# A change to a kernel

A Trainium2 kernel in raw Bass. Each change is traced through the code before it is run; then its result is given, and at the end why.

## The inputs

From the reference program:

~~~python
D_MODEL = 1024
BATCH = 1
SEQ = 256
DEPTH = 1
N_META = 16
EPS = 1e-6
MLA_HEADS = 8
Q_LORA = 384
KV_LORA = 256
QK_NOPE = 64
QK_ROPE = 32
V_DIM = 64
ROPE_BASE = 10000.0
Q_BLOCK = 128
LRU_WIDTH = D_MODEL
LRU_BLOCKS = 8
LRU_BW = LRU_WIDTH // LRU_BLOCKS
CONV_WIDTH = 4
LRU_C = 8.0
N_EXPERTS = 32
TOP_K = 4
D_FF = D_MODEL
SWIGLU_ALPHA = 1.702
SWIGLU_LIMIT = 7.0
EXPERT_BLOCK = 128
OFF_CQ = 0
OFF_CKV = OFF_CQ + Q_LORA
OFF_KR = OFF_CKV + KV_LORA
OFF_RX = OFF_KR + QK_ROPE
OFF_RG = OFF_RX + LRU_WIDTH
OFF_GATE = OFF_RG + LRU_WIDTH
D_IN = OFF_GATE + 2 * D_MODEL
kernel_name = 'hybrid_mla_rglru_moe_meta'
_drawn_inputs = setup_inputs
def setup_inputs(seed: int = 0) -> dict:
    key = jax.random.key(seed)
    ks = jax.random.split(key, 32)
    f32 = jnp.float32
    def nrm(k, shape, scale):
        return jax.random.normal(k, shape, f32) * scale
    def gain(k, shape):
        return 1.0 + 0.01 * jax.random.normal(k, shape, f32)
    L = DEPTH
    a0 = jax.random.uniform(ks[13], (L, LRU_WIDTH), f32, 0.9, 0.999)
    return {
        'x': nrm(ks[0], (BATCH, SEQ, D_MODEL), 1.0),
        'meta_tokens': nrm(ks[1], (N_META, D_MODEL), 1.0),
        'norm_mix_g': gain(ks[2], (L, D_MODEL)),
        'w_in': nrm(ks[3], (L, D_MODEL, D_IN), D_MODEL ** -0.5),
        'b_gate': nrm(ks[4], (L, 2 * D_MODEL), 0.02),
        'q_norm_g': gain(ks[5], (L, Q_LORA)),
        'w_uq': nrm(ks[6], (L, Q_LORA, MLA_HEADS * (QK_NOPE + QK_ROPE)), Q_LORA ** -0.5),
        'kv_norm_g': gain(ks[7], (L, KV_LORA)),
        'w_ukv': nrm(ks[8], (L, KV_LORA, MLA_HEADS * (QK_NOPE + V_DIM)), KV_LORA ** -0.5),
        'w_ao': nrm(ks[9], (L, MLA_HEADS * V_DIM, D_MODEL), (MLA_HEADS * V_DIM) ** -0.5),
        'conv_w': nrm(ks[10], (L, CONV_WIDTH, LRU_WIDTH), CONV_WIDTH ** -0.5),
        'conv_b': nrm(ks[11], (L, LRU_WIDTH), 0.02),
        'w_rg_a': nrm(ks[12], (L, LRU_BLOCKS, LRU_BW, LRU_BW), LRU_BW ** -0.5),
        'b_rg_a': nrm(ks[14], (L, LRU_WIDTH), 0.02),
        'w_rg_x': nrm(ks[15], (L, LRU_BLOCKS, LRU_BW, LRU_BW), LRU_BW ** -0.5),
        'b_rg_x': nrm(ks[16], (L, LRU_WIDTH), 0.02),
        'rg_lambda': jnp.log(a0) - jnp.log1p(-a0),
        'w_ro': nrm(ks[17], (L, LRU_WIDTH, D_MODEL), LRU_WIDTH ** -0.5),
        'w_out': nrm(ks[18], (L, D_MODEL, D_MODEL), D_MODEL ** -0.5),
        'norm_ffn_g': gain(ks[19], (L, D_MODEL)),
        'w_router': nrm(ks[20], (L, D_MODEL, N_EXPERTS), D_MODEL ** -0.5),
        'b_router': nrm(ks[21], (L, N_EXPERTS), 0.01),
        'w_up': nrm(ks[22], (L, N_EXPERTS, D_MODEL, 2 * D_FF), D_MODEL ** -0.5),
        'b_up': nrm(ks[23], (L, N_EXPERTS, 2 * D_FF), 0.02),
        'w_down': nrm(ks[24], (L, N_EXPERTS, D_FF, D_MODEL), D_FF ** -0.5),
        'b_down': nrm(ks[25], (L, N_EXPERTS, D_MODEL), 0.02),
        'norm_final_g': gain(ks[26], (D_MODEL,)),
    }
def setup_inputs(seed=0):
    import zlib
    import numpy as np
    out = dict(_drawn_inputs(seed))
    spreads = {}
    factors = {'b_gate': 3.245,
     'q_norm_g': 4.503,
     'kv_norm_g': 3.686,
     'b_rg_a': 33.802,
     'b_rg_x': 13.977,
     'b_up': 5.218,
     'b_down': 20.99,
     'norm_final_g': 176.431,
     'conv_b': 3.084,
     'norm_ffn_g': 3.097,
     'b_router': 4.33}
    for name, (base, spread) in spreads.items():
        noise = np.random.default_rng([zlib.crc32(name.encode()), seed]).standard_normal(out[name].shape)
        drawn = base * np.exp(spread * noise) if base else spread * noise
        out[name] = __import__('jax').numpy.asarray(drawn.astype(out[name].dtype))
    for name, factor in factors.items():
        out[name] = (out[name] * factor).astype(out[name].dtype)
    return out
~~~

## The kernel

This version passes the check below. Parts that the changes do not touch are left out, as marked.

~~~python
import math
from contextlib import ExitStack
import numpy as np
import concourse.bass as bass
from concourse import mybir
F32 = mybir.dt.float32
I32 = mybir.dt.int32
ALU = mybir.AluOpType
ACT = mybir.ActivationFunctionType
AX_X = mybir.AxisListType.X
P = 128
D = 1024
N_META = 16
SEQ = 256
T = SEQ + N_META
# ... lines 16 to 23 left out
E = 32
TOP_K = 4
F = 1024
# ... lines 27 to 31 left out
OFF_RG = OFF_RX + D
OFF_GATE = OFF_RG + D
KT = D // P
QT = Q_LORA // P
KVT = KV_LORA // P
TT = SEQ // P
# ... lines 38 to 42 left out
CAP = 64
BLOCKS = SEQ // CAP
UNROLL = 4
GROUPS = E // UNROLL
# ... lines 47 to 49 left out
NCOL = E * BLOCKS + UNROLL
VEC_ROWS = [("norm_mix_g", 8), ("q_norm_g", 3), ("kv_norm_g", 2), ("b_gate", 16), ("conv_w", 32),
# ... lines 52 to 58 left out
CA = {}
_n = 0
for _name, _w in (("ones", 128), ("ident", 128), ("mask", 272), ("rot", 32), ("cos", T), ("sin", T)):
# ... lines 62 to 64 left out
CB = {}
_n = 0
for _name, _w in (("upper", 128), ("slot_id", 128), ("pick", NCOL), ("block_base", NCOL)):
# ... lines 68 to 70 left out
def constants():
# ... lines 72 to 86 left out
    b[:, slice(*CB["upper"])] = np.triu(np.ones((P, P), np.float32), 1)
    b[:, slice(*CB["slot_id"])] = np.arange(P) % CAP
    n = np.arange(NCOL)
    b[:2 * E, slice(*CB["pick"])] = (n[None, :] % E == np.arange(2 * E)[:, None] % E)
    b[:, slice(*CB["block_base"])] = CAP * (n // E)
    return a, b
def mixer_loads():
# ... lines 94 to 97 left out
    for p in range(5):
        loads += [("in", OFF_GATE + D + 256 * p, 256)] if p < 4 else []
# ... lines 100 to 106 left out
def load_width(kind, w):
    return {"in": KT * w, "ro": KT * w, "uq": QT * w, "ukv": KVT * w, "ao": 4 * w, "out": 2 * D, "gates": 4 * P}[kind]
# ... lines 109 to 120 left out
def layer(nc, x_in, xT_in, vec_in, ca_in, cb_in, w_mix,
          norm_ffn_g, w_router, b_router, w_exp, b_up, b_down, norm_final_g, out):
    with ExitStack() as ctx:
        def sb(name, shape, dt=F32):
            return ctx.enter_context(nc.sbuf_tensor(name, shape, dt))
        def sem(name):
            return ctx.enter_context(nc.semaphore(name))
        ring = sb("ring", [P, SLOTS, SLOT])
        X = sb("X", [P, TT, D])
# ... lines 130 to 134 left out
        ps = ctx.enter_context(nc.psum_tensor("ps", [P, 8, 512], F32))
        at = [0]
        def view(n, start=None):
            a = at[0] if start is None else start
            if start is None:
                at[0] += n
            assert a + n <= WORK, (a, n)
            return work[:, a:a + n]
        xnT = view(KT * T).rearrange("p (k t) -> p k t", k=KT)
# ... lines 144 to 147 left out
        cq = view(QT * SEQ).rearrange("p (k t) -> p k t", k=QT)
        ckv_at = at[0]
        ckv = view(KVT * T).rearrange("p (k t) -> p k t", k=KVT)
        oT = view(4 * SEQ).rearrange("p (k t) -> p k t", k=4)
        rg_at = at[0]
        rxp = view(2 * (T + 3)).rearrange("p (k t) -> p k t", k=2)
        xc = view(2 * T).rearrange("p (k t) -> p k t", k=2)
        tr = view(2 * T).rearrange("p (k t) -> p k t", k=2)
        ti = view(2 * T).rearrange("p (k t) -> p k t", k=2)
        av = view(2 * T).rearrange("p (k t) -> p k t", k=2)
        th = view(2 * T).rearrange("p (k t) -> p k t", k=2)
        xg = view(2 * SEQ).rearrange("p (k t) -> p k t", k=2)
        ug = view(2 * SEQ).rearrange("p (k t) -> p k t", k=2)
        gel_at = at[0]
        gel = view(KT * SEQ).rearrange("p (k t) -> p k t", k=KT)
        PT = view(2 * 384, cq_at).rearrange("p (b k q) -> p b k q", b=2, k=3)
        S = view(2 * T, ckv_at).rearrange("p (b t) -> p b t", b=2)
        xT = view(KT * T, rg_at).rearrange("p (k t) -> p k t", k=KT)
        sqq = view(QT * SEQ, rg_at + 4 * D - 768).rearrange("p (k t) -> p k t", k=QT)
        sqk = view(KVT * T, cq_at + 1312).rearrange("p (k t) -> p k t", k=KVT)
        rq = view(SEQ, rg_at + 1100)
        rk = view(T, rg_at + 1100 + SEQ)
# ... lines 170 to 176 stand in the diff
        xn2 = view(TT * D).rearrange("p (i d) -> p i d", i=TT)
        gfin = view(D)
        posm = view(TT * NCOL).rearrange("p (i n) -> p i n", i=TT)
        gate = view(TT * NCOL).rearrange("p (i n) -> p i n", i=TT)
        lg = view(TT * E).rearrange("p (i e) -> p i e", i=TT)
        selm = view(TT * E).rearrange("p (i e) -> p i e", i=TT)
        tmp = view(6 * E).rearrange("p (k e) -> p k e", k=6)
        assert at[0] <= q_at + HEADS * SEQ
        at[0] = q_at + HEADS * SEQ
        gffn = view(D)
        wr = view(KT * E).rearrange("p (k e) -> p k e", k=KT)
        brt = view(E)
        cb = view(NCB)
        bup = view(F)
        xeT = view(2 * KT * P).rearrange("p (b k t) -> p b k t", b=2, k=KT)
        assert at[0] <= ckv_at + KVT * T
        at[0] = ckv_at + KVT * T
        sel = view(2 * CAP).rearrange("p (b t) -> p b t", b=2)
        pick = view(TT * P).rearrange("p (i u t) -> p i u t", i=TT, u=2)
        gpick = view(TT * P).rearrange("p (i t) -> p i t", i=TT)
        gpickT = view(2 * TT * P).rearrange("p (b i t) -> p b i t", b=2, i=TT)
        hg = view(512)
# ... lines 199 to 207 left out
        sqf = view(TT * D, hT_at).rearrange("p (i d) -> p i d", i=TT)
        flag_i = sb("flag_i", [1, 1], I32)
        ident = ca[:, slice(*CA["ident"])]
        ones = ca[:, slice(*CA["ones"])]
# ... lines 212 to 216 left out
        slot_id = cb[:, slice(*CB["slot_id"])]
        pick_e = cb[:, slice(*CB["pick"])]
        block_base = cb[:, slice(*CB["block_base"])]
        def v(name, i):
            c = VEC_AT[name] + i
            return vec[:, c:c + 1]
# ... lines 223 to 236 left out
        epsc = col(1)
        mx = col(2)
        nmx = col(2)
        sm = col(2)
        rsm = col(2)
        ss2 = col(2)
        rs2 = col(2)
        top8 = col(16)
        nm1 = col(2)
        ngt = col(2)
        esum = col(2)
        cmax = col(2)
        ssf = col(2)
        ssh = col(4)
        rsf = col(2)
        slot_loaded = [sem(f"slot_loaded{s}") for s in range(SLOTS)]
        weights_used = sem("weights_used")
        const_in, vec_in_s, x_in_s = (
            sem(n) for n in ("const_in", "vec_in_s", "x_in_s"))
        xT_in_s = [sem(f"xT_in{c}") for c in range(4)]
        moe_in, bdn_in, gfin_in = (
            sem(n) for n in ("moe_in", "bdn_in", "gfin_in"))
        dve_chain = sem("dve_chain")
        softplus_in, sp_exp, hc_ready, consts_set = (
# ... lines 261 to 266 stand in the diff
        lora_std, lora_ready, krot_done, qrot_done, rope_ready = (
            sem(n) for n in ("lora_std", "lora_ready", "krot_done", "qrot_done", "rope_ready"))
        scores_done, scores_read, rowmax_ready, exp_done, probs_ready = (
            sem(n) for n in ("scores_done", "scores_read", "rowmax_ready", "exp_done", "probs_ready"))
        probsT_done, probsT_ready, attn_done, attn_ready = (
            sem(n) for n in ("probsT_done", "probsT_ready", "attn_done", "attn_ready"))
        conv_ready, gelu_arg, gelu_tanh, gelu_free, lru_tanh = (
            sem(n) for n in ("conv_ready", "gelu_arg", "gelu_tanh", "gelu_free", "lru_tanh"))
        lru_arg, lru_sqrt, recurrence_done = (
            sem(n) for n in ("lru_arg", "lru_sqrt", "recurrence_done"))
        branch_done, branch_read, out_done, h_half, h_sumsq = (
            sem(n) for n in ("branch_done", "branch_read", "out_done", "h_half", "h_sumsq"))
        h_var, h_std, xn2_ready = (
            sem(n) for n in ("h_var", "h_std", "xn2_ready"))
        wr_ready, hT_done, hT_ready, hT_ready2, logits_done = (
            sem(n) for n in ("wr_ready", "hT_done", "hT_ready", "hT_ready2", "logits_done"))
        mask_ready, gexp_done, pos_done, pos_done_read, gate_ready = (
            sem(n) for n in ("mask_ready", "gexp_done", "pos_done", "pos_done_read", "gate_ready"))
        gateT_done, flag_ready, pick_ready, route_ready = (
            sem(n) for n in ("gateT_done", "flag_ready", "pick_ready", "route_ready"))
        y_zeroed, gather_done, xeT_ready = (
            sem(n) for n in ("y_zeroed", "gather_done", "xeT_ready"))
        gpickT_done, gpickT_ready, hidden_read, glu_ready, sig_done = (
            sem(n) for n in ("gpickT_done", "gpickT_ready", "hidden_read", "glu_ready", "sig_done"))
        lin_ready, act_ready, actT_done, actT_ready, y_ready = (
            sem(n) for n in ("lin_ready", "act_ready", "actT_done", "actT_ready", "y_ready"))
        scat_done, scat_added = (
            sem(n) for n in ("scat_done", "scat_added"))
        last_scat, last_added, f_sumsq, f_var, f_std = (
            sem(n) for n in ("last_scat", "last_added", "f_sumsq", "f_var", "f_std"))
        fin_ready, out_stored = (
            sem(n) for n in ("fin_ready", "out_stored"))
# ... lines 299 to 322 left out
        def _(spe):
            for c in (0, 2):
                spe.dma_start(xT[:, 2 * c:2 * c + 2, :], xT_in[:, 2 * c:2 * c + 2, :]).then_inc(xT_in_s[c], 16)
# ... lines 326 to 355 left out
        def _(pool):
            pool.wait_ge(attn_ready, NU)
            pool.dma_start(gffn, norm_ffn_g[0:1, :].broadcast_to([P, D])).then_inc(moe_in, 16)
            pool.dma_start(wr, w_router[0].rearrange("(k p) e -> p k e", p=P)).then_inc(moe_in, 16)
            pool.dma_start(brt, b_router[0:1, :].broadcast_to([P, E])).then_inc(moe_in, 16)
            pool.dma_start(cb, cb_in[:, :]).then_inc(moe_in, 16)
            for b in range(2):
                pool.dma_start(bup[E * b:E * b + E, :], b_up[0, :, F * b:F * b + F]).then_inc(moe_in, 16)
            pool.wait_ge(y_zeroed, 1)
            for c in range(2):
                pool.dma_start(y[CAP * c:CAP * c + E, :], b_down[0, :, 512 * c:512 * c + 512]).then_inc(bdn_in, 16)
            pool.wait_ge(h_half, 2 * TT)
            pool.dma_start(gfin, norm_final_g.rearrange("(a d) -> a d", a=1).broadcast_to([P, D])).then_inc(gfin_in, 16)
        @block.tensor
        def _(pe):
# ... lines 371 to 381 left out
                return ring[:, slot_of(n), :].rearrange("p (k n) -> p k n", k=k)
            load_at = {}
            for n, (kind, a, w) in enumerate(LOADS):
                load_at[(kind, a)] = n
            def begin(job):
                n = JOB[job]
                if n >= 3:
                    pe.wait_ge(proj_read, n - 2)
                return n % 3
            def in_cols(c):
                for (kind, a), n in load_at.items():
                    if kind == "in" and a <= c < a + LOADS[n][2]:
                        return n, c - a, LOADS[n][2]
            def project(job, c, width, lo, hi, part=0, last=False):
                n, o, w = in_cols(c)
                wait_load(n)
                b = begin(job)
                wv = ring[:, slot_of(n), 0:KT * w].rearrange("p (k n) -> p k n", k=KT)
                for k in range(KT):
                    ins = nc.tensor.matmul(ps[part:part + width, b, 0:hi - lo], wv[:, k, o:o + width],
                                           xnT[:, k, lo:hi], start=(k == 0), stop=(k == KT - 1))
                    if k == 0:
                        settle(ins)
# ... lines 405 to 416 stand in the diff
                pe.wait_ge(xn_ready, k + 1)
                for i in range(2):
                    ins = nc.tensor.matmul(ps[:, i, 0:SEQ], wv[:, k, P * i:P * i + P], xnT[:, k, N_META:T],
                                           start=(k == 0), stop=(k == KT - 1))
                    if k == KT - 1:
                        ins.then_inc(proj_done, 1)
            owed[0] += 1
            project(("cq", 2), OFF_CQ + 2 * P, P, N_META, T)
            for i in range(KVT):
                project(("ckv", i), OFF_CKV + P * i, P, 0, T, last=(i == 0))
            project(("kr", 0), OFF_KR, ROPE, 0, T, part=NOPE, last=True)
            project(("rx", 0), OFF_RX, P, 0, T)
            project(("rx", 1), OFF_RX + P, P, 0, T, last=True)
            pe.wait_ge(const_in, 16)
            pe.wait_ge(lora_sq, 2)
            for k in range(QT):
                ins = nc.tensor.matmul(ps[:, 4, 0:SEQ], ones, sqq[:, k, :], start=(k == 0), stop=(k == QT - 1))
            ins.then_inc(lora_sum, 1)
            for k in range(KVT):
                ins = nc.tensor.matmul(ps[:, 5, 0:T], ones, sqk[:, k, :], start=(k == 0), stop=(k == KVT - 1))
            ins.then_inc(lora_sum, 1)
            pe.wait_ge(proj_read, JOB[("kr", 0)] + 1)
            nc.tensor.matmul(ps[NOPE:QD, 6, 0:T], rotm, kh[NOPE:QD, 0, :], start=True, stop=True).then_inc(krot_done, 1)
# ... lines 440 to 562 left out
            for p in range(4):
                for i in (2 * p, 2 * p + 1):
                    project(("gr", i), OFF_GATE + D + P * i, P, N_META, T, last=(i % 2 == 1))
# ... lines 566 to 593 left out
            def router(i):
                pe.wait_ge(hT_ready, i + 1)
                for k in range(KT):
                    if k == 4:
                        pe.wait_ge(hT_ready2, i + 1)
                    ins = nc.tensor.matmul(ps[:, i, 0:E], hT[:, i, k, :], wr[:, k, :], start=(k == 0), stop=(k == KT - 1))
                ins.then_inc(logits_done, 1)
            pe.wait_ge(proj_read, len(jobs))
            pe.wait_ge(branch_read, 15)
            for i in range(TT):
                for r in range(4):
                    n = load_at[("out", 2 * r)]
                    if i == 0:
                        wait_load(n)
                        if r == 3:
                            pe.wait_ge(branch_read, 16)
                    wv = wslot(n, 2)
                    for k in range(2):
                        for c in range(2):
                            ins = nc.tensor.matmul(ps[:, 2 * i + c, :], mT[:, 2 * r + k, P * i:P * i + P],
                                                   wv[:, k, 512 * c:512 * c + 512],
                                                   start=(r == 0 and k == 0), stop=(r == 3 and k == 1))
                            if i == 0 and k == 0 and c == 0:
                                settle(ins)
                    if i == 1:
                        ins.then_inc(weights_used, 1)
                        if r == 2:
                            turn_h(0)
                if i == 0:
                    ins.then_inc(out_done, 1)
            pe.wait_ge(wr_ready, 1)
# ... lines 625 to 637 stand in the diff
                        ins = nc.tensor.matmul(ps[:, 2 + h, P * j:P * j + P], xn2[:, i, P * (4 * h + j):P * (4 * h + j) + P],
                                               pick[:, i, :, :], start=(i == 0), stop=(i == TT - 1))
                ins.then_inc(gather_done, 1)
            def turn_route(bank, o):
# ... lines 642 to 652 stand in the diff
                    ins = nc.tensor.matmul(ps[:, 6 + c, :], gpickT[CAP * c:CAP * c + CAP, (u + 1) % 2, i, :],
                                           y[CAP * c:CAP * c + CAP, :], start=True, stop=True)
                ins.then_inc(scat_done, 1)
            pe.wait_ge(xn2_ready, TT)
            pe.wait_ge(pick_ready, 1)
            gather(0)
            gather(1)
            pe.wait_ge(gate_ready, 1)
            for i in range(TT):
# ... lines 662 to 670 stand in the diff
                    n = it * UNROLL + u
                    w0 = u * PER_EXPERT
                    def loaded(m):
                        s = (M0 + m) % SLOTS
                        before = sum(16 for q in range(s, M0, SLOTS))
                        pe.wait_ge(slot_loaded[s], it * (16 * UNROLL * PER_EXPERT // SLOTS) + (before + 16 * (m // SLOTS + 1)))
                        return s
                    for k in range(KT):
                        if u % 2 == 0 and k % 4 == 0:
                            pe.wait_ge(xeT_ready, n + (k // 4 + 1))
                        if k % SPAN == 0:
                            s = loaded(w0 + k)
                        for q in range(4):
                            c, b = q % 2, q // 2
                            ins = nc.tensor.matmul(ps[CAP * c:CAP * c + CAP, b, :], xeT[:, u // 2, k, CAP * (u % 2):CAP * (u % 2) + CAP],
                                                   ring[:, s + k % SPAN, 512 * q:512 * q + 512], start=False, stop=(k == KT - 1))
                        if k % SPAN == SPAN - 1:
                            ins.then_inc(weights_used, SPAN)
                        if k == 1:
                            pe.wait_ge(y_ready, n + 1)
                            scatter(u, 0, it)
                    if u % 2 == 0:
# ... lines 693 to 695 left out
                    pe.wait_ge(route_ready, n + 2)
                    pe.wait_ge(hidden_read, n + 1)
                    up_bias((u + 1) % 2)
# ... lines 699 to 706 left out
                    for t in range(4):
# ... lines 708 to 710 left out
                        for k in range(2):
                            f = 2 * t + k
                            g, j = f // 4, f % 4
                            for c in range(2):
                                ins = nc.tensor.matmul(ps[CAP * c:CAP * c + CAP, 5, :], actT[:, j, CAP * g:CAP * g + CAP],
# ... lines 716 to 721 left out
                experts(it)
            with pe.If(over > 0):
                with pe.Fori(1, BLOCKS) as j:
                    with pe.Fori(0, GROUPS) as i:
                        experts(j * GROUPS + i)
                pe.wait_ge(y_ready, BLOCKS * E + 1)
                pe.wait_ge(scat_added, TT * BLOCKS * E + 1)
            pe.wait_ge(y_ready, E + 1)
            pe.wait_ge(scat_added, TT * E + 1)
            for i in range(TT):
                for c in range(2):
                    nc.tensor.matmul(ps[:, (6 if i == 0 else 4) + c, :], gpickT[CAP * c:CAP * c + CAP, 1, i, :],
                                     y[CAP * c:CAP * c + CAP, :], start=True, stop=True).then_inc(last_scat, 1)
        @block.scalar
        def _(act):
            for c in (1, 3):
                act.dma_start(xT[:, 2 * c:2 * c + 2, :], xT_in[:, 2 * c:2 * c + 2, :]).then_inc(xT_in_s[c], 16)
            act.dma_start(vec[:, :], vec_in[:, :]).then_inc(vec_in_s, 16)
            act.dma_start(ca[:, P:], ca_in[:, P:]).then_inc(const_in, 16)
            act.wait_ge(consts_set, 1)
            nc.scalar.activation(dummy, dummy, ACT.Sqrt)
            for c in (0, 2):
# ... lines 744 to 750 stand in the diff
                n = JOB[job]
                kind, i = job
                b = n % 3
                act.wait_ge(proj_done, n + 1)
                if kind == "cq":
                    ins = nc.scalar.activation(cq[:, i, :], ps[:, b, 0:SEQ], ACT.Copy)
                elif kind == "ckv":
                    ins = nc.scalar.activation(ckv[:, i, :], ps[:, b, 0:T], ACT.Copy)
                elif kind == "kr":
                    ins = nc.scalar.activation(kh[NOPE:QD, 0, :], ps[NOPE:QD, b, 0:T], ACT.Copy)
                elif kind == "rx":
                    if i == 0:
                        act.wait_ge(xs_read, 1)
                    if i >= 2:
                        act.wait_ge(conv_ready, i - 1)
                    ins = nc.scalar.activation(rxp[:, i % 2, CONV - 1:], ps[:, b, 0:T], ACT.Copy)
                elif kind == "q":
                    ins = nc.scalar.activation(qh[0:QD, i, :], ps[0:QD, b, 0:SEQ], ACT.Copy)
                elif kind == "k":
                    nc.scalar.activation(kh[0:NOPE, 2 * i, :], ps[0:NOPE, b, 0:T], ACT.Copy)
                    ins = nc.scalar.activation(kh[0:NOPE, 2 * i + 1, :], ps[NOPE:P, b, 0:T], ACT.Copy)
                elif kind == "v":
# ... lines 773 to 779 left out
                elif kind == "ra":
                    if i >= 2:
                        act.wait_ge(recurrence_done, i // 2)
                    ins = nc.scalar.activation(tr[:, i % 2, :], ps[:, b, 0:T], ACT.Tanh, bias=hba[:, i:i + 1], scale=0.5)
                elif kind == "ri":
                    ins = nc.scalar.activation(ti[:, i % 2, :], ps[:, b, 0:T], ACT.Tanh, bias=hbx[:, i:i + 1], scale=0.5)
                elif kind == "gr":
# ... lines 787 to 790 left out
                    ins = nc.scalar.activation(ta[:, i % 4, :], ps[:, b, 0:SEQ], ACT.Tanh, bias=hbg[:, 8 + i:9 + i], scale=0.5)
                else:
                    act.wait_ge(branch_read, 4 + i + 1)
                    ins = nc.scalar.activation(ta[:, i % 4, :], ps[:, b, 0:SEQ], ACT.Tanh, bias=hbg[:, i:i + 1], scale=0.5)
# ... lines 795 to 813 left out
            def attention_exp(s):
# ... lines 815 to 818 left out
                nc.scalar.activation(S[:, s % 2, 0:nk(b)], S[:, s % 2, 0:nk(b)], ACT.Exp, bias=nmx[:, s % 2:s % 2 + 1],
                                     accum_out=sm[:, s % 2:s % 2 + 1]).then_inc(exp_done, 1)
            def gelu(p):
                act.wait_ge(gelu_arg, p + 1)
                nc.scalar.activation(ug, ug, ACT.Tanh, scale=GELU_C).then_inc(gelu_tanh, 1)
            def decay(p):
# ... lines 825 to 827 left out
                for k in range(2):
                    i = 2 * p + k
                    nc.scalar.activation(av[:, k, :], tr[:, k, :], ACT.Exp, bias=hc[:, i:i + 1], scale=hc[:, i:i + 1])
                    nc.scalar.activation(th[:, k, :], tr[:, k, :], ACT.Tanh, bias=nhc[:, i:i + 1],
                                         scale=nhc[:, i:i + 1])
                    ins = nc.scalar.activation(tr[:, k, :], tr[:, k, :], ACT.Exp, bias=hc2[:, i:i + 1],
                                               scale=hc2[:, i:i + 1])
                ins.then_inc(lru_tanh, 1)
            def input_scale(p):
                act.wait_ge(lru_arg, p + 1)
                nc.scalar.activation(th, th, ACT.Sqrt, scale=0.25).then_inc(lru_sqrt, 1)
            for job in jobs:
                read(job)
                if job == ("rx", 1):
                    act.wait_ge(lora_var, 2)
                    nc.scalar.activation(rq, rq, ACT.Sqrt).then_inc(lora_std, 1)
                    nc.scalar.activation(rk, rk, ACT.Sqrt).then_inc(lora_std, 1)
# ... lines 845 to 855 left out
            for i in range(TT):
# ... lines 857 to 867 left out
                nc.scalar.activation(rs2[:, i:i + 1], ss2[:, i:i + 1], ACT.Sqrt).then_inc(h_std, 1)
            act.wait_ge(mask_ready, 1)
            for i in range(TT):
                nc.scalar.activation(lg[:, i, :], lg[:, i, :], ACT.Exp, bias=nm1[:, i:i + 1]).then_inc(gexp_done, 1)
# ... lines 872 to 881 left out
            def experts(it):
                for u in range(UNROLL):
# ... lines 884 to 886 left out
                    nc.scalar.activation(sg, hg, ACT.Sigmoid, scale=ALPHA).then_inc(sig_done, 1)
# ... lines 888 to 900 left out
                experts(it)
            act.wait_ge(flag_ready, 1)
            over = act.value_load(flag_i[0:1, 0:1], min_val=0, max_val=1)
            with act.If(over > 0):
                with act.Fori(1, BLOCKS) as j:
                    with act.Fori(0, GROUPS) as i:
                        experts(j * GROUPS + i)
            nc.scalar.activation(rs2[:, 0:1], rs2[:, 0:1], ACT.Sqrt)
            for i in range(TT):
                for c in range(2):
                    act.wait_ge(last_added, 2 * i + c + 1)
                    nc.scalar.activation(sqf[:, i, 512 * c:512 * c + 512], X[:, i, 512 * c:512 * c + 512], ACT.Square,
                                         accum_out=ssh[:, 2 * i + c:2 * i + c + 1]).then_inc(f_sumsq, 1)
                act.wait_ge(f_var, i + 1)
                nc.scalar.activation(rsf[:, i:i + 1], ssf[:, i:i + 1], ACT.Sqrt).then_inc(f_std, 1)
        @block.vector
        def _(dve):
            chain = [0]
            def link(ins):
                chain[0] += 1
                ins.then_inc(dve_chain, 1)
                dve.wait_ge(dve_chain, chain[0])
            V = nc.vector
# ... lines 924 to 929 stand in the diff
                 .then_inc(xsq_dve, 1)
            dve.wait_ge(vec_in_s, 16)
# ... lines 932 to 940 stand in the diff
            V.tensor_scalar(hbx, vec[:, VEC_AT["b_rg_x"]:VEC_AT["b_rg_x"] + 8], 0.5, None, ALU.mult)
            V.tensor_scalar(hbg, vec[:, VEC_AT["b_gate"]:VEC_AT["b_gate"] + 16], 0.5, None, ALU.mult)
            link(V.tensor_scalar(sp[:, 8:16], lam, -1.0, None, ALU.mult))
            V.tensor_tensor(sp[:, 0:8], sp[:, 8:16], lam, ALU.max).then_inc(softplus_in, 1)
            dve.wait_ge(sp_exp, 1)
            link(V.tensor_scalar(sp[:, 16:24], sp[:, 0:8], 2.0, None, ALU.add))
            link(V.reciprocal(sp[:, 16:24], sp[:, 16:24]))
            link(V.tensor_tensor(sp[:, 16:24], sp[:, 0:8], sp[:, 16:24], ALU.mult))
            link(V.tensor_tensor(sp[:, 0:8], sp[:, 16:24], sp[:, 16:24], ALU.mult))
            link(V.tensor_scalar(sp[:, 24:32], sp[:, 0:8], 1.0 / 17, 1.0 / 15, ALU.mult, ALU.add))
            for d in (13, 11, 9, 7, 5, 3, 1):
                link(V.tensor_tensor(sp[:, 24:32], sp[:, 24:32], sp[:, 0:8], ALU.mult))
                link(V.tensor_scalar(sp[:, 24:32], sp[:, 24:32], 1.0 / d, None, ALU.add))
            link(V.tensor_tensor(sp[:, 24:32], sp[:, 24:32], sp[:, 16:24], ALU.mult))
            link(V.tensor_scalar(sp[:, 8:16], sp[:, 8:16], 0.0, None, ALU.max))
            link(V.scalar_tensor_tensor(out=sp[:, 24:32], in0=sp[:, 24:32], scalar=2.0, in1=sp[:, 8:16],
                                        op0=ALU.mult, op1=ALU.add))
            V.tensor_scalar(hc, sp[:, 24:32], -LRU_C / 2, None, ALU.mult)
            V.tensor_scalar(hc2, sp[:, 24:32], -LRU_C, None, ALU.mult)
            V.tensor_scalar(nhc, sp[:, 24:32], LRU_C / 2, None, ALU.mult).then_inc(hc_ready, 1)
            dve.wait_ge(xn_ready, KT)
            V.memset(rxp[:, :, 0:CONV - 1], 0.0).then_inc(xs_read, 1)
# ... lines 963 to 985 left out
            link(V.reciprocal(rq, rq))
# ... lines 987 to 990 left out
            link(V.reciprocal(rk, rk))
# ... lines 992 to 1040 left out
            def softmax_in(s):
# ... lines 1042 to 1051 left out
                link(V.tensor_reduce(mx[:, k:k + 1], S[:, k, 0:w], AX_X, ALU.max))
                V.tensor_scalar(nmx[:, k:k + 1], mx[:, k:k + 1], -1.0, None, ALU.mult).then_inc(rowmax_ready, 1)
            def softmax_out(s):
# ... lines 1055 to 1057 left out
                link(V.reciprocal(rsm[:, k:k + 1], sm[:, k:k + 1]))
# ... lines 1059 to 1085 left out
                    if i % 2 == 1:
                        recur(i // 2 - 1)
                    conv(i)
                if kind == "rg" and i % 2 == 1:
                    gelu_arg_of(i // 2)
                if kind == "ri" and i % 2 == 1:
                    recur_arg(i // 2)
                if job == ("gr", 1):
                    recur(3)
                if kind == "gr" and i % 2 == 1 and i > 1:
                    merge_rec(i - 3)
                    merge_rec(i - 2)
            merge_rec(KT - 2)
            merge_rec(KT - 1)
            for i in range(KT):
                merge_attn(i)
            def pick_tokens(n):
                at_slot = slot_id.rearrange("p (i u t) -> p i u t", i=1, u=2).broadcast_to([P, TT, 2, CAP])
                wanted = posm[:, :, bass.ds(n, 2)].rearrange("p i (u t) -> p i u t", t=1).broadcast_to([P, TT, 2, CAP])
                V.tensor_tensor(pick, at_slot, wanted, ALU.is_equal).then_inc(pick_ready, 1)
            def route(n, par):
                for i in range(TT):
                    V.tensor_scalar(gpick[:, i, :], slot_id, posm[:, i, bass.ds(n, 1)], gate[:, i, bass.ds(n, 1)],
# ... lines 1109 to 1119 stand in the diff
                                       op0=ALU.mult, op1=ALU.mult).then_inc(xn2_ready, 1)
            dve.wait_ge(x_in_s, 16 * TT)
            for i in range(TT):
                if i == 0:
                    dve.wait_ge(out_done, 1)
                else:
                    dve.wait_ge(weights_used, M0)
                for c in range(2):
                    xi = X[:, i, 512 * c:512 * c + 512]
                    ins = V.scalar_tensor_tensor(out=xi, in0=ps[:, 2 * i + c, :], scalar=0.5, in1=xi,
                                                 op0=ALU.mult, op1=ALU.add)
                    ins.then_inc(h_half, 1)
                if i == 0:
                    V.memset(y, 0.0).then_inc(y_zeroed, 1)
# ... lines 1134 to 1139 stand in the diff
                dve.wait_ge(hT_done, 2 * i + 2)
                V.tensor_copy(hT[:, i, 4:8, :], ps[:, 5 + 2 * i, :].rearrange("p (k t) -> p k t", k=4))\
                 .then_inc(hT_ready2, 1)
                if i == 1:
                    logits(0)
                    dve.wait_ge(h_sumsq, i + 1)
                    V.tensor_scalar(ss2[:, i:i + 1], ss2[:, i:i + 1], 1.0 / D, EPS, ALU.mult, ALU.add).then_inc(h_var, 1)
                dve.wait_ge(h_std, i + 1)
                link(V.reciprocal(rs2[:, i:i + 1], rs2[:, i:i + 1]))
                if i == 0:
                    normed(0)
            ins = logits(1)
            link(ins)
            V.tensor_scalar(nm1.rearrange("p (i k) -> p i k", k=1), t8[:, :, 0:1], -1.0, None, ALU.mult)
            k4 = t8[:, :, TOP_K - 1:TOP_K].broadcast_to([P, TT, E])
            gt, eq, rank = (tmp[:, 2 * q:2 * q + 2, :] for q in range(3))
            V.tensor_tensor(eq, lg, k4, ALU.is_equal)
            link(V.tensor_tensor(gt, lg, k4, ALU.is_gt))
            link(V.tensor_reduce(ngt, gt, AX_X, ALU.add))
            for i in range(TT):
                ins = V.tensor_tensor_scan(rank[:, i, :], ones[:, 0:E], eq[:, i, :], ngt[:, i:i + 1], ALU.mult, ALU.add)
            link(ins)
            link(V.scalar_tensor_tensor(out=eq, in0=rank, scalar=TOP_K + 0.5, in1=eq, op0=ALU.is_lt, op1=ALU.mult))
            V.tensor_tensor(selm, gt, eq, ALU.add).then_inc(mask_ready, 1)
            normed(1)
            dve.wait_ge(mask_ready, 1)
            dve.wait_ge(pos_done, 1)
            link(V.scalar_tensor_tensor(out=rank, in0=ps[:, 2, 0:TT * E].rearrange("p (i e) -> p i e", i=TT), scalar=1.0,
                                        in1=selm, op0=ALU.add, op1=ALU.mult))
            for j in range(BLOCKS + 1):
                w = min(E, NCOL - E * j)
                bb = block_base[:, E * j:E * j + w].rearrange("p (a n) -> p a n", a=1).broadcast_to([P, TT, w])
                ins = V.scalar_tensor_tensor(out=posm[:, :, E * j:E * j + w], in0=rank[:, :, 0:w], scalar=-1.0,
                                             in1=bb, op0=ALU.add, op1=ALU.subtract)
                if j == 0:
                    link(ins)
                    pick_tokens(0)
            dve.wait_ge(gexp_done, TT)
            link(V.tensor_tensor(lg, lg, selm, ALU.mult))
            link(V.tensor_reduce(esum, lg, AX_X, ALU.add))
            link(V.reciprocal(esum, esum))
            for i in range(TT):
                for j in range(BLOCKS + 1):
                    w = min(E, NCOL - E * j)
# ... lines 1184 to 1192 stand in the diff
            dve.sem_inc(scat_added, 1)
            def add_scattered(n, i):
                dve.wait_ge(scat_done, n * TT + (i + 1))
                xi = X[:, i, :].rearrange("p (c n) -> p c n", c=2)
                V.tensor_tensor(xi, ps[:, 6:8, :], xi, ALU.add).then_inc(scat_added, 1)
            def experts(it):
                for u in range(UNROLL):
                    n = it * UNROLL + u
                    if u % 2 == 0:
                        dve.wait_ge(gather_done, n + 2)
                        pick_tokens(n + 2)
                    dve.wait_ge(gpickT_done, n + 1)
                    route(n + 1, (u + 1) % 2)
                    add_scattered(n, 0)
                    dve.wait_ge(weights_used, n * PER_EXPERT + (M0 + KT))
                    V.tensor_scalar(hg, ps[:, 0, :], LIMIT, None, ALU.min).then_inc(glu_ready, 1)
                    V.tensor_scalar(hl, ps[:, 1, :], LIMIT, -LIMIT, ALU.min, ALU.max).then_inc(hidden_read, 1)
                    dve.wait_ge(hidden_read, n + 1)
                    V.scalar_tensor_tensor(out=hl, in0=hl, scalar=1.0, in1=hg, op0=ALU.add, op1=ALU.mult)\
                     .then_inc(lin_ready, 1)
                    dve.wait_ge(lin_ready, n + 1)
                    dve.wait_ge(sig_done, n + 1)
                    V.tensor_tensor(act_h, hl, sg, ALU.mult).then_inc(act_ready, 1)
# ... lines 1216 to 1228 left out
            def final_var(i):
                dve.wait_ge(f_sumsq, 2 * i + 2)
                link(V.tensor_tensor(ssf[:, i:i + 1], ssh[:, 2 * i:2 * i + 1], ssh[:, 2 * i + 1:2 * i + 2], ALU.add))
                V.tensor_scalar(ssf[:, i:i + 1], ssf[:, i:i + 1], 1.0 / D, EPS, ALU.mult, ALU.add).then_inc(f_var, 1)
            def final_norm(i):
                dve.wait_ge(f_std, i + 1)
                link(V.reciprocal(rsf[:, i:i + 1], rsf[:, i:i + 1]))
# ... lines 1236 to 1246 left out
_INS = ["x", "xT", "vec", "ca", "cb", "w_mix",
        "norm_ffn_g", "w_router", "b_router", "w_exp", "b_up", "b_down", "norm_final_g"]
def kernel(**inputs):
# ... lines 1250 to 1254 left out
    arrays["xT"] = np.ascontiguousarray(h0.T.reshape(KT, P, T).transpose(1, 0, 2))
    arrays["w_mix"] = pack_mixer(arrays)
    arrays["ca"], arrays["cb"] = constants()
    up = arrays.pop("w_up")[0].reshape(E, KT // SPAN, SPAN, P, 2 * F).transpose(0, 1, 3, 2, 4)
    down = arrays.pop("w_down")[0].reshape(E, 4 // SPAN, 2 * SPAN, P, D).transpose(0, 1, 3, 2, 4)
    arrays["w_exp"] = np.concatenate([up.reshape(E, KT // SPAN, P, SPAN * SLOT), down.reshape(E, 4 // SPAN, P, SPAN * SLOT)],
# ... lines 1261 to 1267 left out
    args.append(nc.dram_tensor("out_0_dram", (1, SEQ, D), F32, kind="ExternalOutput").ap())
# ... lines 1269 to 1271 left out
~~~

## The check

Each version is built for the chip and then run in the instruction-level simulator with its race detector on. The run must end, and the outputs must be finite and agree with the reference within bounds. A version can fail by a data race, a semaphore race, a deadlock, NaN or inf, wrong values, a read of memory that it has not written, or a refusal by the build. The simulator fills memory that was never written with NaN and refuses most reads of bytes that still belong to an earlier tile. The race detector takes semaphore waits and drains, with what follows from them, as order. Queue order serves between TensorE's matmuls and transposes, except in the row-tile case below; on another engine it does not order a compute instruction's write after an earlier compute instruction's read, whatever the distance. It also counts as data races, when nothing orders them, two engines on one PSUM bank and 32-partition quadrant, reads included; two matmuls from different row tiles of one tiling mode into one bank and quadrant; and two Pool instructions in which different Q7 cores both read or both write the same 16 partitions, the cores being counted from each operand's start partition. A wait on an engine's compute instruction covers its earlier compute instructions. Most reads of SBUF or PSUM bytes last written under another tensor's name are refused, padding included.

## Change 1, to the kernel above

~~~diff
--- before.py
+++ after.py
@@ -170,7 +170,8 @@
         ropeu = view(2 * SEQ, gel_at + 6 * SEQ).rearrange("p (k t) -> p k t", k=2)
         q_at = KT * T
         xsq = view(KT * T, q_at).rearrange("p (k t) -> p k t", k=KT)
-        rx_std = view(T, rg_at + KT * T)
+        rx_std = view(T // 4, rg_at + KT * T)
+        spread = view(P, rg_at + KT * T + T)
         mT = view(KT * SEQ, rg_at).rearrange("p (k t) -> p k t", k=KT)
         ta = view(4 * SEQ, rg_at + 2 * (T + 3) + 10 * T).rearrange("p (k t) -> p k t", k=4)
         at[0] = 0
@@ -261,6 +262,8 @@
             sem(n) for n in ("softplus_in", "sp_exp", "hc_ready", "consts_set"))
         xsq_act, xsq_dve, xsum_done, xstd_done, xn_ready = (
             sem(n) for n in ("xsq_act", "xsq_dve", "xsum_done", "xstd_done", "xn_ready"))
+        rstd_ready, rstd_done, sel0_ready, logits_read = (
+            sem(n) for n in ("rstd_ready", "rstd_done", "sel0_ready", "logits_read"))
         xs_read = sem("xs_read")
         proj_done, proj_read, lora_sq, lora_sum, lora_var = (
             sem(n) for n in ("proj_done", "proj_read", "lora_sq", "lora_sum", "lora_var"))
@@ -405,12 +408,24 @@
                 ins.then_inc(proj_done, 1)
                 if last:
                     owed[0] += 1
+            def keep_clock(bank, n):
+                for _ in range(n):
+                    nc.tensor.matmul(ps[:, bank, 0:P], ones, ones, start=True, stop=True)
             pe.wait_ge(consts_set, 1)
+            keep_clock(6, 9)
+            Q = T // 4
             for k in range(KT):
                 if k % 2 == 0:
                     pe.wait_ge((xsq_act, xsq_dve)[k // 2 % 2], k // 4 + 1)
-                ins = nc.tensor.matmul(ps[:, 7, 0:T], ones, xsq[:, k, :], start=(k == 0), stop=(k == KT - 1))
+                for q in range(4):
+                    ins = nc.tensor.matmul(ps[32 * q:32 * q + 32, 7, 0:Q], ones[:, 0:32], xsq[:, k, Q * q:Q * q + Q],
+                                           start=(k == 0), stop=(k == KT - 1))
             ins.then_inc(xsum_done, 1)
+            pe.wait_ge(rstd_ready, 1)
+            for q in range(4):
+                ins = nc.tensor.matmul(ps[:, 6, Q * q:Q * q + Q], spread[32 * q:32 * q + 32, :], rx_std[32 * q:32 * q + 32, :],
+                                       start=True, stop=True)
+            ins.then_inc(rstd_done, 1)
             wait_load(load_at[("in", 0)])
             wv = wslot(load_at[("in", 0)], KT)
             for k in range(KT):
@@ -625,13 +640,22 @@
             router(0)
             turn_h(1)
             router(1)
+            def up_bias(par):
+                for q in range(4):
+                    c, b = q % 2, q // 2
+                    nc.tensor.matmul(ps[CAP * c:CAP * c + CAP, b, :], sel[E * b:E * b + E, par, :],
+                                     bup[E * b:E * b + E, 512 * c:512 * c + 512], start=True, stop=False)
+            pe.wait_ge(sel0_ready, 1)
+            pe.wait_ge(logits_read, 1)
+            up_bias(0)
+            keep_clock(7, 4)
             pe.wait_ge(mask_ready, 1)
             nc.tensor.matmul(ps[:, 2, 0:E], upper, selm[:, 0, :], start=True, stop=True)
             nc.tensor.matmul(ps[:, 2, E:2 * E], ones, selm[:, 0, :], start=True, stop=False, skip_group_check=True)
             nc.tensor.matmul(ps[:, 2, E:2 * E], upper, selm[:, 1, :], start=False, stop=True, skip_group_check=True)\
               .then_inc(pos_done, 1)
-            nc.tensor.matmul(ps[:, 1, 64:64 + E], ones, selm[:, 0, :], start=True, stop=False)
-            nc.tensor.matmul(ps[:, 1, 64:64 + E], ones, selm[:, 1, :], start=False, stop=True).then_inc(pos_done, 1)
+            nc.tensor.matmul(ps[:, 5, 0:E], ones, selm[:, 0, :], start=True, stop=False)
+            nc.tensor.matmul(ps[:, 5, 0:E], ones, selm[:, 1, :], start=False, stop=True).then_inc(pos_done, 1)
             def gather(h):
                 for j in range(4):
                     for i in range(TT):
@@ -642,11 +666,6 @@
                 for i in range(TT):
                     ins = nc.tensor.transpose(ps[:, bank, o + P * i:o + P * i + P], gpick[:, i, :], ident)
                 ins.then_inc(gpickT_done, 1)
-            def up_bias(par):
-                for q in range(4):
-                    c, b = q % 2, q // 2
-                    nc.tensor.matmul(ps[CAP * c:CAP * c + CAP, b, :], sel[E * b:E * b + E, par, :],
-                                     bup[E * b:E * b + E, 512 * c:512 * c + 512], start=True, stop=False)
             def scatter(u, i, it):
                 pe.wait_ge(scat_added, (it * UNROLL + u) * TT + (i + 1))
                 for c in range(2):
@@ -662,9 +681,8 @@
                 ins = nc.tensor.transpose(ps[:, 4, P * i:P * i + P], gate[:, i, 0:P], ident)
             ins.then_inc(gateT_done, 1)
             pe.wait_ge(route_ready, 1)
+            pe.wait_ge(pos_done_read, 1)
             turn_route(5, 0)
-            pe.wait_ge(pos_done_read, 1)
-            up_bias(0)
             pe.wait_ge(bdn_in, 32)
             def experts(it):
                 for u in range(UNROLL):
@@ -744,7 +762,7 @@
                 act.wait_ge(xT_in_s[c], 16)
                 nc.scalar.activation(xsq[:, 2 * c:2 * c + 2, :], xT[:, 2 * c:2 * c + 2, :], ACT.Square).then_inc(xsq_act, 1)
             act.wait_ge(xsum_done, 1)
-            nc.scalar.activation(rx_std, ps[:, 7, 0:T], ACT.Sqrt, bias=epsc, scale=1.0 / D).then_inc(xstd_done, 1)
+            nc.scalar.activation(rx_std, ps[:, 7, 0:T // 4], ACT.Sqrt, bias=epsc, scale=1.0 / D).then_inc(xstd_done, 1)
             act.wait_ge(softplus_in, 1)
             nc.scalar.activation(sp[:, 0:8], sp[:, 0:8], ACT.Exp, scale=-1.0).then_inc(sp_exp, 1)
             def read(job):
@@ -924,6 +942,9 @@
             V.memset(dummy, 1.0)
             V.memset(epsc, EPS)
             V.memset(ones, 1.0).then_inc(consts_set, 1)
+            link(V.memset(spread, 0.0))
+            for q in range(4):
+                ins = V.memset(spread[32 * q:32 * q + 1, :], 1.0)
             for c in (1, 3):
                 dve.wait_ge(xT_in_s[c], 16)
                 V.tensor_tensor(xsq[:, 2 * c:2 * c + 2, :], xT[:, 2 * c:2 * c + 2, :], xT[:, 2 * c:2 * c + 2, :], ALU.mult)\
@@ -932,9 +953,10 @@
             dve.wait_ge(xstd_done, 1)
             for c in (0, 2):
                 dve.wait_ge(xT_in_s[c], 16)
-            link(V.reciprocal(rx_std, rx_std))
+            V.reciprocal(rx_std, rx_std).then_inc(rstd_ready, 1)
+            dve.wait_ge(rstd_done, 1)
             for k in range(KT):
-                V.scalar_tensor_tensor(out=xnT[:, k, :], in0=xT[:, k, :], scalar=v("norm_mix_g", k), in1=rx_std,
+                V.scalar_tensor_tensor(out=xnT[:, k, :], in0=xT[:, k, :], scalar=v("norm_mix_g", k), in1=ps[:, 6, 0:T],
                                        op0=ALU.mult, op1=ALU.mult).then_inc(xn_ready, 1)
             lam = vec[:, VEC_AT["rg_lambda"]:VEC_AT["rg_lambda"] + 8]
             V.tensor_scalar(hba, vec[:, VEC_AT["b_rg_a"]:VEC_AT["b_rg_a"] + 8], 0.5, None, ALU.mult)
@@ -1109,11 +1131,18 @@
                                     ALU.is_equal, ALU.mult)
                 V.tensor_scalar(sel[0:2 * E, par, :], ones[0:2 * E, 0:CAP], pick_e[0:2 * E, bass.ds(n, 1)], None, ALU.mult)\
                  .then_inc(route_ready, 1)
+            def route_first():
+                for i in range(TT):
+                    ins = V.tensor_scalar(gpick[:, i, :], slot_id, posm[:, i, 0:1], gate[:, i, 0:1],
+                                          ALU.is_equal, ALU.mult)
+                ins.then_inc(route_ready, 1)
             t8 = top8.rearrange("p (i k) -> p i k", i=TT)
             def logits(i):
                 dve.wait_ge(logits_done, i + 1)
                 link(V.scalar_tensor_tensor(out=lg[:, i, :], in0=ps[:, i, 0:E], scalar=rs2[:, i:i + 1], in1=brt,
                                             op0=ALU.mult, op1=ALU.add))
+                if i == 1:
+                    dve.sem_inc(logits_read, 1)
                 return V.max(t8[:, i, :], lg[:, i, :])
             def normed(i):
                 V.scalar_tensor_tensor(out=xn2[:, i, :], in0=X[:, i, :], scalar=rs2[:, i:i + 1], in1=gffn,
@@ -1134,6 +1163,8 @@
                     dve.wait_ge(moe_in, 16 * 6)
                     g8 = vec[:, VEC_AT["norm_ffn_g"]:VEC_AT["norm_ffn_g"] + KT].rearrange("p (k a) -> p k a", a=1)
                     V.tensor_tensor(wr, wr, g8.broadcast_to([P, KT, E]), ALU.mult).then_inc(wr_ready, 1)
+                    V.tensor_scalar(sel[0:2 * E, 0, :], ones[0:2 * E, 0:CAP], pick_e[0:2 * E, 0:1], None, ALU.mult)\
+                     .then_inc(sel0_ready, 1)
                 if i == 0:
                     dve.wait_ge(h_sumsq, i + 1)
                     V.tensor_scalar(ss2[:, i:i + 1], ss2[:, i:i + 1], 1.0 / D, EPS, ALU.mult, ALU.add).then_inc(h_var, 1)
@@ -1184,9 +1215,9 @@
                     ins = V.tensor_scalar(gate[:, i, E * j:E * j + w], lg[:, i, 0:w], esum[:, i:i + 1], None, ALU.mult)
             ins.then_inc(gate_ready, 1)
             dve.wait_ge(gate_ready, 1)
-            route(0, 0)
+            route_first()
             dve.wait_ge(pos_done, 2)
-            V.tensor_reduce(cmax[:, 0:1], ps[:, 1, 64:64 + E], AX_X, ALU.max).then_inc(pos_done_read, 1)
+            V.tensor_reduce(cmax[:, 0:1], ps[:, 5, 0:E], AX_X, ALU.max).then_inc(pos_done_read, 1)
             dve.wait_ge(pos_done_read, 1)
             link(V.tensor_scalar(cmax[:, 1:2], cmax[:, 0:1], CAP + 0.5, None, ALU.is_gt))
             V.tensor_copy(flag_i[0:1, 0:1], cmax[0:1, 1:2]).then_inc(flag_ready, 1)
~~~

### Trace

1. The diff, hunk by hunk.
- Views: `rx_std` shrinks to `T // 4` = 68 columns; new `spread`, 128 columns at `rg_at + KT*T + T`.
- Four new semaphores: `rstd_ready`, `rstd_done`, `sel0_ready`, `logits_read`.
- PE start: `keep_clock(6, 9)` into bank 6; the sum of squares becomes four column tiles `ps[32q:32q+32, 7, 0:68]`; four new matmuls from `spread[32q:32q+32]` and `rx_std[32q:32q+32]` into `ps[:, 6, 68q:68q+68]`.
- PE router: `up_bias(0)` (banks 0, 1) moves before `mask_ready`; `keep_clock(7, 4)`; the counts move from bank 1 to `ps[:, 5, 0:E]`.
- PE: the old `up_bias` definition is removed; `pos_done_read` is awaited before `turn_route(5, 0)`.
- ACT: Sqrt reads `ps[:, 7, 0:68]`.
- DVE: memsets of `spread`; the reciprocal increments `rstd_ready`; `xnT` takes `in1=ps[:, 6, 0:T]` after `rstd_done`.
- DVE: `route_first`, `logits_read`, the early `sel[:, 0]` write with `sel0_ready`; `cmax` reads bank 5.

2. Does `spread` collide with another view? `xT` covers `rg_at` to `rg_at+2176`. `rx_std` covers 2176 to 2244 and `spread` 2448 to 2576, both relative to `rg_at`. `rxp` is 550 long and `xc`, `tr`, `ti`, `av` are 544 each, so `av` covers 2182 to 2726. `av` is first written in `decay`, far behind `xn_ready`, which follows `rstd_done`. `sqq` starts at 4096 − 768 = 3328. No live overlap. All are views of `work`, so the tensor name does not change.

3. Is `spread` written before PE reads it? `link(V.memset(spread, 0.0))` orders the zero fill before the four one-partition memsets at partitions 0, 32, 64, 96. These carry no increment. PE waits `rstd_ready`, raised by the later DVE reciprocal, and a wait on an engine's compute instruction covers its earlier compute instructions. `pe.wait_ge(rstd_ready, 1)` closes it.

4. `keep_clock(6, 9)`: `ones` is written by `V.memset(ones, 1.0).then_inc(consts_set, 1)`, and PE waits `consts_set` first. These are full 128×128 matmuls into bank 6, which nobody reads at this point. Queue order holds between them.

5. The sum of squares. For k = 0, q = 0..3: outputs at partitions 0–31, 32–63, 64–95, 96–127 of bank 7, columns 0:68, moving operand `xsq[:, 0, 0:68]` up to `xsq[:, 0, 204:272]`. K is 128 from partition 0, so all four share one row tile and differ in column tile. Does one `start` wipe another group? The Trainium skill, "PSUM — Partial Sum Buffer", states that a first matmul clears bits only on the quadrants it writes, and that groups in different quadrants are independent. For k = 1..7 each quadrant accumulates; k = 7, q = 3 raises `xsum_done`. Quadrant q then holds the sums of tokens 68q to 68q+67. ACT reads all 128 partitions × 68 columns, all written.

6. The broadcast matmuls, by value. For q, the stationary operand is `spread[32q:32q+32, :]`, K = 32, M = 128, with ones in its first row only. The output is `rx_std[32q, t]` on all 128 partitions, at columns 68q to 68q+68. The four pieces cover 0:272 = T. Each has `start=True, stop=True`, so cleared bits leave earlier data readable. Taken one at a time, the values are right.

7. The same matmuls, by tile. Operands start at partitions 0, 32, 64, 96 with K = 32, so q = 0..3 fall in four different row tiles of one tiling mode. Every output is `ps[:, 6, ...]`: bank 6, all four quadrants. Is there any order between them? The loop is

`ins = nc.tensor.matmul(ps[:, 6, Q * q:Q * q + Q], spread[32 * q:32 * q + 32, :], rx_std[32 * q:32 * q + 32, :], start=True, stop=True)`

with `pe.wait_ge(rstd_ready, 1)` before it and only `ins.then_inc(rstd_done, 1)` after q = 3. No wait or drain stands between q = 0 and q = 1. The Trainium skill, "PSUM — Partial Sum Buffer", states that different row tiles cannot access one bank at once, that software must synchronise them, and that disjoint columns of one bank and quadrant still collide. The check does not accept queue order across row tiles of one tiling mode in one bank and quadrant. The passing code separates its row tiles by bank: `up_bias` sends rows `E*b` to bank `b`, and `scatter` sends rows `CAP*c` to bank `6 + c`. This loop does not. The pair q = 0, q = 1 is a counted data race on every schedule.

8. Could the build stop it earlier? The Trainium skill, "TensorE: Matmul & The Clock Gate", allows tile positions 0/32/64/96 matching the operands' start partitions; both operands start at 32q. It also carries a remark on a quadrant-3 fault in the bus table, so q = 3 leaves some doubt. The four new semaphores must fit; the total cannot be formed from the printed lines. The `xnT` instruction has one PSUM tensor input, which is legal for DVE. No refusal follows from the printed lines.

9. DVE reads `ps[:, 6, 0:T]` after `dve.wait_ge(rstd_done, 1)`. The next printed writer of bank 6 is the `krot_done` matmul, behind `pe.wait_ge(xn_ready, k + 1)` up to 8. Ordered. The removed `link` on the reciprocal is replaced by the path `rstd_ready` → PE → `rstd_done`.

10. `up_bias(0)` moved early. Banks 0 and 1 hold the logits. `logits(1)` links its read, then `dve.sem_inc(logits_read, 1)` follows the chain wait, which also covers `logits(0)`. `sel[:, 0]` comes through `sel0_ready`, after `dve.wait_ge(moe_in, 96)`, which also covers `bup` and `pick_e`. The groups stay open until the first expert; the counts left bank 1, and `gather` uses banks 2 and 3. The `oT` users of the bytes under `sel` sit in lines left out.

11. `keep_clock(7, 4)`: the last DVE read of bank 7 is `ps[:, 5 + 2*i]` at i = 1, raising `hT_ready2` to 2, awaited in `router(1)` at k = 4. That wait closes it. Bank 5 for the counts was read at i = 0, awaited in `router(0)`. `turn_route(5, 0)` now waits `pos_done_read`, after the `cmax` read.

12. Any deadlock or count change? `logits_read` needs `logits_done` = 2, raised before PE's wait. `pos_done_read` needs `pos_done` = 2, raised before `gather`. `route_first` raises `route_ready` once, as `route(0, 0)` did, so `n + 2` still holds.

13. Weighing. The router-side moves are each closed by a printed wait. The four broadcast matmuls of step 7 write one bank and the same quadrants from four row tiles with nothing between them; this is certain and comes at the start of the kernel. A refusal of the tile at partition 96 is possible but not shown. The forecast is a data race on bank 6.

Verdict before the run: it fails with a data race (chance of passing: 5 in 100).

### Result

The version failed with a data race.

~~~text
PsumBankConflict: PSUM bank conflict (core 0): PE WRITE(ps) and the earlier PE WRITE(ps) both use PSUM bank 6, partitions 0-31, and nothing orders them: the earlier instruction is PE instruction #42 and engine PE is only synchronized with PE instructions through #41. PSUM collision: two Tensor Engine matmuls from different row tiles (stationary operands at SBUF partitions 0 and 32, tiling mode 32x128) write the same PSUM bank quadrant (partitions 0-127 and 0-127) without ordering. The PE array runs different row tiles of one tiling mode concurrently; on trn2 this is NRT error 1004 (PSUM_COLLISION) at 4 or more fp32 columns per matmul and silently wrong sums at 1-2 columns.
Prior Instruction I-623 :  PE Matmult wait:S[rstd_ready]>=1 out=[dt.float32@ps_set+3072:[[4096, 128], [1, 68]]] in=[dt.float32@work_set+12448:[[16800, 32], [1, 68]], dt.float32@work_set+12720:[[16800, 32], [1, 128]]] start_tensor_calc=True stop_tensor_calc=True tile_size=(32, 128) tile_position=(0, 0) 
Current Instruction I-624 :  PE Matmult out=[dt.float32@ps_set+3140:[[4096, 128], [1, 68]]] in=[dt.float32@work_set+550048:[[16800, 32], [1, 68]], dt.float32@work_set+550320:[[16800, 32], [1, 128]]] start_tensor_calc=True stop_tensor_calc=True tile_size=(32, 128) tile_position=(32, 0) 
~~~

## Trying a fix

Step 7 found it: I-623 and I-624, PE instructions #42 and #41's unordered successor in the `rstd_done` loop, are q = 0 and q = 1. Outputs +3072 and +3140 both lie in bank 6, at tile positions (0, 0) and (32, 0). A repair must give each row tile its own bank; banks 4 to 7 serve.

~~~diff
--- before.py
+++ after.py
@@ -424,5 +424,5 @@
             pe.wait_ge(rstd_ready, 1)
             for q in range(4):
-                ins = nc.tensor.matmul(ps[:, 6, Q * q:Q * q + Q], spread[32 * q:32 * q + 32, :], rx_std[32 * q:32 * q + 32, :],
+                ins = nc.tensor.matmul(ps[:, 4 + q, 0:Q], spread[32 * q:32 * q + 32, :], rx_std[32 * q:32 * q + 32, :],
                                        start=True, stop=True)
             ins.then_inc(rstd_done, 1)
@@ -957,5 +957,7 @@
             dve.wait_ge(rstd_done, 1)
             for k in range(KT):
-                V.scalar_tensor_tensor(out=xnT[:, k, :], in0=xT[:, k, :], scalar=v("norm_mix_g", k), in1=ps[:, 6, 0:T],
+                V.scalar_tensor_tensor(out=xnT[:, k, :].rearrange("p (q t) -> p q t", q=4),
+                                       in0=xT[:, k, :].rearrange("p (q t) -> p q t", q=4),
+                                       scalar=v("norm_mix_g", k), in1=ps[:, 4:8, 0:T // 4],
                                        op0=ALU.mult, op1=ALU.mult).then_inc(xn_ready, 1)
             lam = vec[:, VEC_AT["rg_lambda"]:VEC_AT["rg_lambda"] + 8]
~~~

Each row tile now owns one of banks 4 to 7, and DVE reads them as four runs of 68 tokens matching `xT`. ACT's read of bank 7 precedes `rstd_ready`. The projections first write banks 0 and 1, and the sums in banks 4 and 5 follow the wait for `xn_ready` 8. The four-bank read is new but has the shape of `add_scattered`. A second fault hidden in the moved router work, whose neighbours are partly left out, is the main risk. Chance of passing: 85 in 100.

The patched version passed the check.

The run confirms that one bank per row tile passes the check; the patched version was not run on a chip. The patch cures the fault and adds no wait; it gives up only the single-bank layout, and occupies banks 4 to 7 instead. "A repair must give each row tile its own bank" is too strong: a wider `spread` with K = 128, or a wait between the matmuls of different row tiles, would also order or remove the pair; neither was run. In the cause, "#42 and #41's unordered successor" is wrong: I-623 is #42, I-624 comes after it, and #41 is only the last instruction that PE is synchronized through.

## Why change 1 failed

The rule stands in the message and in the Trainium skill, "PSUM — Partial Sum Buffer": different row tiles of one tiling mode may not write one bank and quadrant unordered, even at disjoint columns. The passing kernel's row-tiled `up_bias` and `scatter` were protected by one bank per row tile (`b`, `6 + c`); the broadcast loop is new. A chip would be harmed: at 68 columns, above the threshold of 4, the skill page reports error 1004 (this kernel not run on a chip).

The trace in hindsight. Step 7 decided it and holds. Step 8's doubt about partition 96 is settled for the build and the simulator only: the patched version keeps `spread[32 * q:32 * q + 32, :]` for q = 3, and the four semaphores fit. Steps 2, 9, 10 and 11 rested partly on left-out lines: the start of `decay`, other users of banks 5, 6 and 7, and the `oT` users of the bytes under `sel`. The patched version leaves the `spread` layout and the router-side moves unchanged, so the check accepts them. Step 9's order for bank 6 now has to hold for banks 4 to 7, and the check accepts that too. The trace named no second fault, and the run showed none.

To carry over. When a change adds matmuls whose operands start at different 32-partition offsets with K below 128, list the PSUM bank and quadrants of each output. Two row tiles of one tiling mode whose outputs share a quadrant need separate banks, or a wait or an explicit drain between them, because disjoint columns and queue order do not separate them.
